# A change to a kernel

A Trainium2 kernel in raw Bass for eight cores. Each change is traced through the code before it is run; then its result is given, and at the end why.

## The inputs

From the reference program:

~~~python
D_MODEL = 1024
BATCH = 1
SEQ = 1024
DEPTH = 1
N_MEM = 256
MLSTM_HEADS = 4
MLSTM_HEAD_DIM = D_MODEL // 8
SB_HEADS = 4
SB_HEAD_DIM = D_MODEL // 16
MEM_HEADS = 4
MEM_HEAD_DIM = D_MODEL // 16
D_MLSTM = MLSTM_HEADS * MLSTM_HEAD_DIM
D_SB = SB_HEADS * SB_HEAD_DIM
D_MEMX = MEM_HEADS * MEM_HEAD_DIM
D_MIX = D_MLSTM + D_SB + D_MEMX
CONV_WIDTH = 4
CHUNK = 128
Q_BLOCK = 128
EPS = 1e-6
SPLIT_SIZES = (D_MLSTM,) * 5 + (MLSTM_HEADS, MLSTM_HEADS) + (D_SB,) * 4 + (D_MEMX,) * 2
D_IN = sum(SPLIT_SIZES)
kernel_name = "hybrid_mlstm_stickbreak_memxattn_layer"
_drawn_inputs = setup_inputs
def setup_inputs(seed: int = 0) -> dict:
    key = jax.random.key(seed)
    ks = jax.random.split(key, 16)
    f32 = jnp.float32
    nrm = lambda k, s: jax.random.normal(k, s, f32)
    return {
        "x": nrm(ks[0], (BATCH, SEQ, D_MODEL)),
        "mem": nrm(ks[1], (BATCH, N_MEM, D_MODEL)),
        "g_pre": 1.0 + 0.05 * nrm(ks[2], (D_MODEL,)),
        "w_in": nrm(ks[3], (D_MODEL, D_IN)) * D_MODEL ** -0.5,
        "conv_w": nrm(ks[4], (CONV_WIDTH, 2 * D_MLSTM)) * CONV_WIDTH ** -0.5,
        "conv_b": 0.01 * nrm(ks[5], (2 * D_MLSTM,)),
        "i_bias": 0.1 * nrm(ks[6], (MLSTM_HEADS,)),
        "f_bias": jnp.linspace(3.0, 6.0, MLSTM_HEADS, dtype=f32) + 0.1 * nrm(ks[7], (MLSTM_HEADS,)),
        "g_mlstm_head": 1.0 + 0.05 * nrm(ks[8], (D_MLSTM,)),
        "g_sb_head": 1.0 + 0.05 * nrm(ks[9], (D_SB,)),
        "g_mem_head": 1.0 + 0.05 * nrm(ks[10], (D_MEMX,)),
        "g_mem": 1.0 + 0.05 * nrm(ks[11], (D_MODEL,)),
        "w_mem_kv": nrm(ks[12], (D_MODEL, 2 * D_MEMX)) * D_MODEL ** -0.5,
        "w_out": nrm(ks[13], (D_MIX, D_MODEL)) * D_MIX ** -0.5,
        "g_post": 1.0 + 0.05 * nrm(ks[14], (D_MODEL,)),
    }
def setup_inputs(seed=0):
    import zlib
    import numpy as np
    out = dict(_drawn_inputs(seed))
    spreads = {}
    factors = {'conv_b': 21.575,
     'i_bias': 200.0,
     'g_mlstm_head': 15.199,
     'g_sb_head': 4.649,
     'g_mem_head': 4.639,
     'g_mem': 3.259}
    for name, (base, spread) in spreads.items():
        noise = np.random.default_rng([zlib.crc32(name.encode()), seed]).standard_normal(out[name].shape)
        drawn = base * np.exp(spread * noise) if base else spread * noise
        out[name] = __import__('jax').numpy.asarray(drawn.astype(out[name].dtype))
    for name, factor in factors.items():
        out[name] = (out[name] * factor).astype(out[name].dtype)
    return out
~~~

## The kernel

This version passes the check below. Parts that the changes do not touch are left out, as marked.

~~~python
from contextlib import ExitStack
import concourse.bass as bass
from concourse import mybir
ALU = mybir.AluOpType
ACT = mybir.ActivationFunctionType
AX_X = mybir.AxisListType.X
F32 = mybir.dt.float32
F32R = mybir.dt.float32r
BF16 = mybir.dt.bfloat16
NCORES = 8
P = 128
S = 1024
D = 1024
KT = D // P
NT = S // P
OWN = NT - 1
PRIOR = S - P
HALF = 512
NM = 256
H = 4
DH = 128
DA = 64
CW = 4
VW = DH + 1
HALO = 4
NQ = P + HALO
EPS = 1e-6
NEG = -1e30
C_QM, C_KM, C_VM, C_OM, C_ZM, C_IF = 0, 512, 1024, 1536, 2048, 2560
C_QS, C_KS, C_VS, C_ZS, C_QC, C_ZC = 2568, 2824, 3080, 3336, 3592, 3848
PT_CW, PT_CB, PT_GPRE, PT_GMEM, PT_GHEAD, N_PT = 0, 32, 40, 48, 56, 64
PW = 256
# ... lines 33 to 40 stand in the diff
             "z_m0": C_ZM, "z_m1": C_ZM + PW}
IN_PANELS = list(PANEL_COL)
# ... lines 43 to 53 stand in the diff
BANK |= {"q_sc": 0, "k_m00": 2, "k_m01": 3, "k_m10": 0, "k_m11": 1, "q_m0": 2, "q_m1": 3}
V_ORDER = [OWN] + list(range(OWN))
BANK |= {f"v_m0_{t}": n % 4 for n, t in enumerate(V_ORDER)}
BANK |= {"q_m2": 0, "q_m3": 1, "k_m20": 2, "k_m21": 3, "z_sc": 0, "k_m30": 2, "k_m31": 3}
BANK |= {f"v_m1_{t}": (1, 0, 2, 3)[n] for n, t in enumerate(V_ORDER[:4])}
BANK |= {"oz0": 1}
BANK |= {f"v_m1_{t}": (0, 2, 3)[n % 3] for n, t in enumerate(V_ORDER[4:])}
BANK |= {"oz1": 1, "out_b": 3, "out_a": 2}
GROUPS = list(BANK)
G = {name: n for n, name in enumerate(GROUPS)}
WARM_UP = 10
LOW = 2 * KT
WEIGHTS_STAY = [(0, i, k) for k in range(KT) for i in range(2)] + [(1, 0, k) for k in range(KT)]
WEIGHTS_MOVE = [(i, 0, k) for k in range(KT) for i in range(2)] + [(0, 1, k) for k in range(KT)]
PASSES = ((0, 0), (1, 0), (0, 1))
CONV = [("k", 0), ("k", 1), ("q", 0), ("q", 1), ("q", 2), ("q", 3), ("k", 2), ("k", 3)]
ROUNDS = [(0, 1), (2, 3), (4, 5), (6,)]
def hybrid_block(nc, x, x_t, gate_in, mem, mem_t, params, w_in, w_vs, w_mem, w_out, g_post, out):
    with ExitStack() as ctx:
        def sem(name):
# ... lines 74 to 109 left out
        panel_at("T", r_t, "wt")
        panel_at("K", r_kst, "wk")
        def home_of(name):
            return "VS" if name == "v_s" else HOME[name]
# ... lines 114 to 125 left out
        mt = place(again(r_kst), "mt", [P, 2, KT, NM], F32R)
        m_raw = place(again(r_kst, KT * NM * 4), "m_raw", [P, KT, NM])
        k_stack = place(again(r_kst), "k_stack", [P, H, S], F32R)
        xr_03 = place(again(r_t), "xr_03", [P, 4, D])
# ... lines 130 to 132 left out
        xr_45 = place(again(r_k), "xr_45", [P, 2, D])
# ... lines 134 to 139 left out
        xr_67 = place(again(r_v[0]), "xr_67", [P, 2, D])
        mraw = place(again(r_v[1]), "mraw", [P, 2, D])
        v_s = place(again(r_v[1]), "v_s", [P, NT, H * DA])
# ... lines 143 to 145 left out
        x_own, gpost = place(q, "x_own", [P, D]), place(q, "gpost", [P, D])
        rs_bc = place(again(r_bc), "rs_bc", [P, S])
        result = place(again(r_bc), "result", [P, D])
# ... lines 149 to 154 left out
        k_c = place(r_c, "k_c", [P, 2, NM])
# ... lines 156 to 167 left out
        rm_bc = place(q, "rm_bc", [P, NM])
# ... lines 169 to 175 left out
        gates = place(r_c, "gates", [P, D])
        r_gate["end"] = r_c["at"]
        q = again(r_gate)
        q_c = place(q, "q_c", [P, 2, P])
# ... lines 180 to 212 left out
        sso = place(r_c, "sso", [P, 2])
        rso = place(r_c, "rso", [P, 1])
        ps = ctx.enter_context(nc.psum_tensor("ps", [P, 8 * HALF], F32))
        def bank(b, n=HALF, off=0, parts=P):
            return ps[0:parts, b * HALF + off:b * HALF + off + n]
# ... lines 218 to 222 left out
        s_raw = {home: sem(f"s_raw_{home}") for home in ("S0", "S1", "S2", "T", "K", "H0", "H1", "H2")}
# ... lines 224 to 226 left out
        sq_act, sq_dve, means_ready, factors_ready, bc_done, bc_ready = (sem(n) for n in (
            "sq_act", "sq_dve", "means_ready", "factors_ready", "bc_done", "bc_ready"))
        norms_ready = sem("norms_ready")
        kc_copied, ks_copied, kc_scaled, ks_scaled, ks_high, ks_lowed = (sem(n) for n in (
            "kc_copied", "ks_copied", "kc_scaled", "ks_scaled", "ks_high", "ks_lowed"))
# ... lines 232 to 234 left out
        pj_done = sem("pj_done")
# ... lines 236 to 254 left out
        out_squared, res_ready = sem("out_squared"), sem("res_ready")
# ... lines 256 to 263 left out
        def release_of(name):
            return bank_free[BANK[name]], sum(BANK[n] == BANK[name] for n in GROUPS[:G[name] + 1])
# ... lines 266 to 280 left out
        def _(sp):
# ... lines 282 to 284 left out
            def panel(name, after=()):
                assert name == PANELS[len(fetched)], name
                before = [n for n in fetched if HOME[n] == HOME[name]]
                fetched.append(name)
                if before and before[-1] in LAST_USE:
                    sp.wait_ge(pj_done, G[LAST_USE[before[-1]]] + 1)
                src = (w_mem[("mem_k", "mem_v").index(name)] if name in ("mem_k", "mem_v") else w_vs if name == "v_s"
                       else w_out[int(name[3])] if name[:3] == "out" else w_in[IN_PANELS.index(name)])
                sp.dma_start(w_raw(name), src).then_inc(s_raw[HOME[name]], 16)
            for n in range(KT // 2):
                ks = slice(2 * n, 2 * n + 2)
                sp.dma_start(w_raw("k_s")[:, ks, :], w_in[IN_PANELS.index("k_s")][:, ks, :]).then_inc(s_ks[n], 16)
                sp.dma_start(x_raw[:, ks, 0:HALF], x_t[0][:, ks, :]).then_inc(s_xt[n], 16)
                if n == 0:
                    sp.dma_start(pt[:, :], params).then_inc(s_par, 16)
            fetched.append("k_s")
            for n in range(KT // 2):
                ks = slice(2 * n, 2 * n + 2)
                sp.dma_start(x_raw[:, ks, HALF:S], x_t[1][:, ks, :]).then_inc(s_xt[KT // 2 + n], 16)
            panel("mem_k")
# ... lines 305 to 312 stand in the diff
            panel("k_m0")
            panel("q_s")
            sp.wait_ge(sq_act, 2)
            sp.wait_ge(sq_dve, 2)
            panel("q_c")
            for h in range(H):
                sp.wait_ge(ks_lowed, h + 1)
                sp.dma_start(head_part(k_stack, h + 1)[:, h, :].bitcast(F32),
                             head_part(ks_low, h)[:, h // 2, :].bitcast(F32)).then_inc(ks_moved[h], 16)
            panel("v_m0")
            panel("q_m0")
            panel("k_m1")
            panel("q_m1")
# ... lines 326 to 334 stand in the diff
            sp.wait_ge(kv_done, len(ROUNDS))
            sp.wait_ge(n_done, 1)
            sp.dma_start(x_own[:, :], x[PRIOR:S, :]).then_inc(s_end, 16)
            sp.dma_start(gpost[:, :], bass.AP(g_post.tensor, 0, [[0, P], [1, D]])).then_inc(s_end, 16)
            panel("out2")
            panel("out3")
            sp.wait_ge(pj_done, G["v_m1_1"] + 1)
            panel("out0")
            sp.wait_ge(pj_done, G["v_m1_3"] + 1)
            panel("out1")
            for half in range(2):
                sp.wait_ge(res_ready, half + 1)
                cs = slice(HALF * half, HALF * half + HALF)
                sp.dma_start(out[:, cs], result[:, cs]).then_inc(s_result, 16)
            sp.wait_ge(s_result, 32)
        @block.gpsimd
        def _(pool):
            chain = Chain(pool, self_pool)
            chain(pool.memset(ident[:, :], 0.0))
            pool.affine_select(out=ident[:, :], in_=ident[:, :], compare_op=ALU.not_equal, fill=1.0, base=0,
# ... lines 355 to 368 left out
            pool.affine_select(out=maskb[:, :], in_=maskb[:, :], compare_op=ALU.is_gt, fill=NEG, base=0,
                               pattern=[[-1, P]], channel_multiplier=1)
            pool.affine_select(out=maskd[:, :], in_=maskd[:, :], compare_op=ALU.is_ge, fill=NEG, base=0,
                               pattern=[[1, P]], channel_multiplier=-1).then_inc(consts_ready, 1)
            lowered = []
            def low(name):
                assert name == LOW_POOL[len(lowered)], name
                lowered.append(name)
                pool.wait_ge(w_hi, HI_ORDER.index(name) + 1)
                raw, hi, lo = w_raw(name), w_part(name, 0), w_part(name, 1)
                for k in range(0, KT, PIECE):
                    ks = slice(k, k + PIECE)
                    ins = pool.tensor_tensor(lo[:, ks, :], raw[:, ks, :], hi[:, ks, :].bitcast(F32), ALU.subtract)
                ins.then_inc(w_lo, 1)
            low("v_s")
            low("k_m0")
            pool.wait_ge(bc_ready, 1)
            pool.wait_ge(ks_copied, 4)
            for m in range(2):
                for n in range(2):
# ... lines 389 to 410 stand in the diff
            low("out2")
            low("out0")
            low("out1")
        @block.tensor
        def _(pe):
            htp, mtp = (ht[:, 0], ht[:, 1]), (mt[:, 0], mt[:, 1])
            def wait_high(name):
                pe.wait_ge(w_hi, HI_ORDER.index(name) + 1)
            def wait_low(name):
                if name in LOW_DVE:
                    pe.wait_ge(w_lo_dve, LOW_DVE.index(name) + 1)
                else:
                    pe.wait_ge(w_lo, LOW_POOL.index(name) + 1)
            def open_group(name):
                before = [n for n in GROUPS[:G[name]] if BANK[n] == BANK[name]]
                if before:
                    pe.wait_ge(*release_of(before[-1]))
                return BANK[name]
            def product(dst, stat, move, passes, panel, first=0, end=3 * KT):
                for n in range(first, end):
# ... lines 431 to 437 left out
            def features(name, panel, a, tok, first=0, end=3 * KT, src=htp):
                if first == 0:
                    open_group(name)
                last = product(bank(BANK[name], tok.stop - tok.start),
                               lambda i, k: w_part(panel, i)[:, k, P * a:P * a + P],
                               lambda j, k: src[j][:, k, tok], WEIGHTS_STAY, panel, first, end)
                if end == 3 * KT:
                    last.then_inc(pj_done, 1)
                return last
            def tokens(name, panels, t, src=htp):
                open_group(name)
                for a, panel in enumerate(panels):
                    n = VSW if panel == "v_s" else PW
                    last = product(bank(BANK[name], n, PW * a), lambda i, k: src[i][:, k, P * t:P * t + P],
                                   lambda j, k: w_part(panel, j)[:, k, 0:n], WEIGHTS_MOVE, panel)
                last.then_inc(pj_done, 1)
            def token_part(name, panel, t, part):
                if part == 0:
                    open_group(name)
                last = product(bank(BANK[name], PW), lambda i, k: htp[i][:, k, P * t:P * t + P],
                               lambda j, k: w_part(panel, j)[:, k, :], WEIGHTS_MOVE, panel, KT * part, KT * part + KT)
                if part == 2:
                    last.then_inc(pj_done, 1)
# ... lines 461 to 466 left out
                for n in range(KT // 2):
                    if half == 0:
                        pe.wait_ge(ks_hi, n + 1)
                    for k in (2 * n, 2 * n + 1):
                        pe.wait_ge(lo_done, KT * half + k + 1)
                        for a in range(2):
                            features(f"k_s{half}{a}", "k_s", a, tok, 2 * k, 2 * k + 2)
                    if n:
                        if half == 0:
                            pe.wait_ge(ks_lo, n)
                        for a in range(2):
                            features(f"k_s{half}{a}", "k_s", a, tok, LOW + 2 * n - 2, LOW + 2 * n)
                if half == 0:
                    pe.wait_ge(ks_lo, KT // 2)
                for a in range(2):
                    features(f"k_s{half}{a}", "k_s", a, tok, LOW + KT - 2)
            pe.wait_ge(m_lo, KT)
            for n in range(2):
                features(f"mem_k{n}", "mem_k", n, slice(0, NM), src=mtp)
            for t in range(2):
# ... lines 487 to 493 stand in the diff
                                         ident[:, :], start=True, stop=True)
                    last.then_inc(bc_done, 1)
            tokens("q_sc", ("q_s", "q_c"), OWN)
            def gate_sums():
                pe.wait_ge(lf_ready, 1)
                pe.wait_ge(consts_ready, 1)
                pe.matmul(bank(7, OWN * H, H), tri[:, 0, :], lf[:, 0:OWN, :], start=True, stop=False,
                          skip_group_check=True)
                pe.matmul(bank(7, OWN * H), ones[:, :], lf_behind[:, :, :], start=False, stop=False,
                          skip_group_check=True)
                pe.matmul(bank(7, H, NT * H), tri[:, 1, :], lf[:, OWN, :], start=False, stop=True,
                          skip_group_check=True).then_inc(sums_done, 1)
            def key_part(a, half, part):
                features(f"k_m{a}{half}", f"k_m{a // 2}", a % 2, slice(HALF * half, HALF * half + HALF), KT * part,
                         KT * part + KT)
            def queries_turned():
                pe.wait_ge(qt_ready, 1)
                pe.wait_ge(bc_ready, 2)
                for m in range(2):
# ... lines 513 to 553 left out
            def sb_values(h):
# ... lines 555 to 557 left out
                for t in range(NT):
                    last = pe.matmul(bank(7, DA, DA * h), share_of(h)[:, P * t:P * t + P],
                                     v_s[:, t, DA * h:DA * h + DA], start=(t == 0), stop=(t == NT - 1))
                last.then_inc(av_done, 1)
            def own_queries(m):
# ... lines 563 to 572 left out
                last.then_inc(pj_done, 1)
            def mem_scores():
# ... lines 575 to 577 left out
                for h in range(H):
                    last = pe.matmul(bank(4 + h % 2, NM, NM * (h // 2)), head_part(q_c, h)[:, h // 2, :],
                                     head_part(k_c, h)[:, h // 2, :], start=True, stop=True)
# ... lines 581 to 599 left out
            def own_scores(p):
# ... lines 601 to 607 left out
                for n, h in enumerate((2 * p, 2 * p + 1)):
# ... lines 609 to 622 left out
            def turn_keys(p, r):
# ... lines 624 to 631 left out
                for j, t in enumerate(ROUNDS[r]):
# ... lines 633 to 636 left out
            def add_state(p, r):
# ... lines 638 to 642 left out
                for j, t in enumerate(ROUNDS[r]):
# ... lines 644 to 734 left out
            tokens("z_sc", ("z_s", "z_c"), OWN)
# ... lines 736 to 743 left out
            tokens("oz0", ("o_m0", "z_m0"), OWN)
# ... lines 745 to 760 left out
            tokens_of = lambda a, panel, first, end: product(
                bank(BANK["oz1"], PW, PW * a), lambda i, k: htp[i][:, k, PRIOR:S],
                lambda j, k: w_part(panel, j)[:, k, :], WEIGHTS_MOVE, panel, first, end)
            tokens_of(0, "o_m1", 0, LOW)
            inter(1)
            tokens_of(0, "o_m1", LOW, 3 * KT)
            tokens_of(1, "z_m1", 0, 3 * KT).then_inc(pj_done, 1)
            def y_part(k, i):
                return yt_sc[i][:, k - H, :] if k >= H else yt_m[k // 2][i][:, k % 2, :]
            def output_b(ks, first, last_of_all):
                for k in ks:
                    for n, (i, j) in enumerate(PASSES):
                        for a, panel in enumerate(("out2", "out3")):
                            ins = pe.matmul(bank(BANK["out_b"], PW, PW * a), y_part(k, i), w_part(panel, j)[:, k, :],
                                            start=(first and k == ks[0] and n == 0 and a == 0),
                                            stop=(last_of_all and k == ks[-1] and n == 2 and a == 1),
                                            skip_group_check=True)
                return ins
            def output_a(ks, first, last_of_all):
                for k in ks:
                    for n, (i, j) in enumerate(PASSES):
                        ins = pe.matmul(bank(BANK["out_a"]), y_part(k, i), htp[j][:, k, 0:HALF],
                                        start=(first and k == ks[0] and n == 0),
                                        stop=(last_of_all and k == ks[-1] and n == 2))
                return ins
            early = [4, 5, 6, 7, 0, 1]
            pe.wait_ge(yt_high, 2)
            pe.wait_ge(yt_low, 2)
            open_group("out_a")
            wait_low("out1")
# ... lines 791 to 798 stand in the diff
            output_a([2, 3], False, True).then_inc(pj_done, 1)
        @block.scalar
        def _(act):
            chain = Chain(act, self_act)
            def func(dst, src, f, **kwargs):
                return act.activation(dst, src, f, **kwargs)
            act.preload_act_table_set("natural_log_exp_and_others")
            raised = []
            def high(name):
                assert name == HI_ORDER[len(raised)], name
                raised.append(name)
                act.wait_ge(s_raw[HOME[name]], 16 * sum(HOME[n] == HOME[name] and n != "k_s"
                                                        for n in PANELS[:PANELS.index(name) + 1]))
                func(w_part(name, 0), w_raw(name), ACT.Copy).then_inc(w_hi, 1)
            def x_high(half, n):
                tok = slice(HALF * half, HALF * half + HALF)
                act.wait_ge(s_xt[KT // 2 * half + n], 16)
                for k in (2 * n, 2 * n + 1):
                    func(ht[:, 0, k, tok], x_raw[:, k, tok], ACT.Copy, scale=pt[:, PT_GPRE + k:PT_GPRE + k + 1]
                         ).then_inc(hi_done, 1)
            def copy_group(name, dst, n, copied, count):
                act.wait_ge(pj_done, G[name] + 1)
                func(dst, bank(BANK[name], n), ACT.Copy).then_inc(copied, 1)
                act.wait_ge(copied, count)
                act.sem_inc(bank_free[BANK[name]], 1)
            def squares(src, t):
                chain(func(ps[:, 4 * HALF:6 * HALF], src, ACT.Square, accum_out=ssx[:, t:t + 1]))
                act.sem_inc(sq_act, 1)
            act.wait_ge(s_par, 16)
            for n in range(KT // 2):
                act.wait_ge(s_ks[n], 16)
                ks = slice(2 * n, 2 * n + 2)
                func(w_part("k_s", 0)[:, ks, :], w_raw("k_s")[:, ks, :], ACT.Copy).then_inc(ks_hi, 1)
                x_high(0, n)
            for n in range(KT // 2):
                x_high(1, n)
            high("mem_k")
            act.wait_ge(s_mt, 16)
            for k in range(KT):
                func(mt[:, 0, k, :], m_raw[:, k, :], ACT.Copy, scale=pt[:, PT_GMEM + k:PT_GMEM + k + 1]
                     ).then_inc(m_hi, 1)
            for a in range(2):
                copy_group(f"k_s0{a}", k_s[:, a, 0:HALF], HALF, ks_copied, a + 1)
            high("mem_v")
            for a in range(2):
                copy_group(f"k_s1{a}", k_s[:, a, HALF:S], HALF, ks_copied, a + 3)
# ... lines 845 to 855 stand in the diff
            squares(mraw[:, 0, :], NT)
            for n in range(2):
                copy_group(f"mem_v{n}", v_c[:, n, :], NM, kc_copied, n + 3)
            act.wait_ge(means_ready, 1)
            chain(func(rsx[:, :], rsx[:, :], ACT.Ln))
            func(rsx[:, :], rsx[:, :], ACT.Exp, scale=-0.5).then_inc(factors_ready, 1)
            high("k_m0")
            high("q_s")
            act.wait_ge(bc_done, 1)
            func(rs_bc[:, :], ps[:, 4 * HALF:6 * HALF], ACT.Copy).then_inc(bc_ready, 1)
            func(rm_bc[:, :], bank(6, NM), ACT.Copy).then_inc(bc_ready, 1)
            high("q_c")
            for h in range(H):
                act.wait_ge(ks_scaled, h // 2 + 1)
                func(head_part(k_stack, h)[:, h, :], head_part(k_s, h)[:, h // 2, :], ACT.Copy).then_inc(ks_high, 1)
            act.wait_ge(fabs_ready, 1)
            chain(func(fabs[:, :, :], fabs[:, :, :], ACT.Exp, scale=-1.0))
            func(fabs[:, :, :], fabs[:, :, :], ACT.Ln, bias=onec[:, :]).then_inc(fsoft, 1)
            own_rs = rsx[:, OWN:OWN + 1]
            act.wait_ge(pj_done, G["q_sc"] + 1)
            b = BANK["q_sc"]
            for i in range(2):
                func(q_twice[:, :, i, :], bank(b, PW).rearrange("p (h e) -> p h e", h=H), ACT.Copy, scale=own_rs)
            func(sq[:, 0:PW], bank(b, PW, PW), ACT.Copy, scale=own_rs).then_inc(qt_ready, 1)
# ... lines 880 to 883 left out
            func(q_c[:, :, :].rearrange("p m t -> p (m t)"), bank(4, PW), ACT.Copy).then_inc(q_ready, 1)
            high("v_m0")
            act.wait_ge(mx_ready, 1)
            for h in range(H):
                at_max = 2 * (h % 2) + h // 2
                c = func(pc[:, NM * h:NM * h + NM], bank(4 + h % 2, NM, NM * (h // 2)), ACT.Exp,
                         bias=nmx[:, at_max:at_max + 1], scale=DA ** -0.5, accum_out=sums[:, h:h + 1])
# ... lines 891 to 894 left out
            for h in range(H):
                c = func(dm[:, h, :], dm[:, h, :], ACT.Exp, bias=cols[:, NT + 1, h:h + 1])
            c.then_inc(d_ready, 1)
            act.preload_act_table_set("sigmoid_and_others")
            def conv_first(kind, a):
                src, first, dst, c = conv_tile(kind, a)
                act.wait_ge(cv_scaled, conv_no(kind, a))
                func(dst, src[:, first:], ACT.Identity, bias=pt[:, PT_CB + c:PT_CB + c + 1],
                     scale=pt[:, PT_CW + 3 * KT + c:PT_CW + 3 * KT + c + 1]).then_inc(cv_first, 1)
# ... lines 904 to 908 left out
            def sb_keep(h):
# ... lines 910 to 912 left out
                func(keep_of(h)[:, :], z, ACT.Sigmoid, scale=-(DA ** -0.5)).then_inc(k_ready, 1)
            def sb_beta(h):
                if h:
                    act.wait_ge(t_done, 2 * h)
                func(beta[:, :], z, ACT.Sigmoid, scale=DA ** -0.5).then_inc(b_ready, 1)
            def copy_values(p, n, t):
                name = f"v_m{p}_{t}"
                act.wait_ge(pj_done, G[name] + 1)
                func(v_m[p][:, t, :, 0:DH], bank(BANK[name], PW).rearrange("p (h e) -> p h e", h=2), ACT.Copy,
                     scale=rsx[:, t:t + 1]).then_inc(v_ready[p], 1)
                act.wait_ge(v_ready[p], n + 1)
                act.sem_inc(bank_free[BANK[name]], 1)
# ... lines 925 to 927 left out
            def norm_factors(n, cs):
                act.preload_act_table_set("natural_log_exp_and_others")
                act.wait_ge(means_ready, n + 1)
                chain(func(means[:, cs], means[:, cs], ACT.Ln))
                func(means[:, cs], means[:, cs], ACT.Exp, scale=-0.5).then_inc(norms_ready, 1)
            def turned_high(n, dst, width, first):
                act.wait_ge(yt_done, n)
                for m in range(width // P):
                    c = func(dst[0][:, m, :], bank(6, P, P * m), ACT.Copy,
                             scale=pt[:, PT_GHEAD + first + m:PT_GHEAD + first + m + 1])
                c.then_inc(yt_high, 1)
            sb_keep(0)
            sb_beta(0)
            turned_shares(0)
            sb_keep(1)
            turned_shares(1)
            high("q_m0")
            sb_beta(1)
            sb_keep(2)
            conv_first("k", 0)
            sb_beta(2)
            sb_keep(3)
            sb_beta(3)
            conv_sigmoid("k", 0)
            conv_first("k", 1)
            act.wait_ge(mem_sums_done, 1)
            for n, t in enumerate(V_ORDER[:2]):
                copy_values(0, n, t)
            conv_sigmoid("k", 1)
# ... lines 957 to 970 stand in the diff
            high("v_m1")
            conv_first("q", 2)
# ... lines 973 to 979 stand in the diff
            conv_sigmoid("k", 2)
            norm_factors(1, slice(0, 2 * H + 2))
            act.preload_act_table_set("sigmoid_and_others")
            high("z_m0")
            high("o_m1")
            conv_first("k", 3)
            copy_values(1, 0, V_ORDER[0])
            turned_high(1, yt_sc, HALF, H)
            copy_values(1, 1, V_ORDER[1])
            conv_sigmoid("k", 3)
            for n, t in enumerate(V_ORDER[2:4]):
                copy_values(1, n + 2, t)
            high("z_m1")
            def gate_sigmoid(p):
                act.wait_ge(pj_done, G[f"oz{p}"] + 1)
                if p:
                    act.wait_ge(z_gated, 1)
                func(og[:, :], bank(BANK[f"oz{p}"]), ACT.Sigmoid, scale=own_rs).then_inc(oz_sig, 1)
            gate_sigmoid(0)
            copy_values(1, 4, V_ORDER[4])
            high("out2")
            copy_values(1, 5, V_ORDER[5])
            high("out3")
            turned_high(2, yt_m[0], PW, 0)
            copy_values(1, 6, V_ORDER[6])
            high("out0")
            copy_values(1, 7, V_ORDER[7])
            high("out1")
# ... lines 1008 to 1018 stand in the diff
            chain = Chain(dve, self_dve)
            def squares(src, t):
                chain(dve.scalar_tensor_tensor(out=ps[:, 6 * HALF:8 * HALF], in0=src, scalar=1.0, in1=src, op0=ALU.mult,
                                               op1=ALU.mult, accum_out=ssx[:, t:t + 1]))
                dve.sem_inc(sq_dve, 1)
            def x_low(half, n):
                tok = slice(HALF * half, HALF * half + HALF)
                for k in (2 * n, 2 * n + 1):
                    dve.wait_ge(hi_done, KT * half + k + 1)
                    dve.scalar_tensor_tensor(out=ht[:, 1, k, tok], in0=x_raw[:, k, tok],
                                             scalar=pt[:, PT_GPRE + k:PT_GPRE + k + 1],
                                             in1=ht[:, 0, k, tok].bitcast(F32), op0=ALU.mult, op1=ALU.subtract
                                             ).then_inc(lo_done, 1)
            lowered = []
            def low(name):
                assert name == LOW_DVE[len(lowered)], name
                lowered.append(name)
                dve.wait_ge(w_hi, HI_ORDER.index(name) + 1)
                dve.tensor_tensor(w_part(name, 1), w_raw(name), w_part(name, 0).bitcast(F32), ALU.subtract
                                  ).then_inc(w_lo_dve, 1)
# ... lines 1039 to 1047 left out
            low("mem_k")
# ... lines 1049 to 1053 left out
            low("mem_v")
            dve.wait_ge(ident_ready, 1)
            dve.tensor_copy(sel[:, :, :], ident[0:H, 0:H].unsqueeze(2).broadcast_to([H, H, P]))
            dve.wait_ge(s_x[0], 16)
            dve.wait_ge(warm_ready, 1)
            squares(xr_03[:, 1, :], 1)
            squares(xr_03[:, 3, :], 3)
            dve.wait_ge(s_x[1], 16)
            squares(xr_45[:, 1, :], 5)
            dve.wait_ge(s_x[2], 16)
            squares(xr_67[:, 1, :], 7)
            dve.wait_ge(s_mem, 16)
            squares(mraw[:, 1, :], NT + 1)
            dve.wait_ge(sq_act, 5)
            dve.tensor_scalar(rsx[:, :], ssx[:, :], 1.0 / D, EPS, ALU.mult, ALU.add).then_inc(means_ready, 1)
            dve.wait_ge(factors_ready, 1)
            def low_part_of_keys(h):
                dve.wait_ge(ks_high, h + 1)
                dve.tensor_tensor(head_part(ks_low, h)[:, h // 2, :], head_part(k_s, h)[:, h // 2, :],
                                  head_part(k_stack, h)[:, h, :].bitcast(F32), ALU.subtract).then_inc(ks_lowed, 1)
            for t in range(NT):
                dve.wait_ge(pj_done, G[f"v_s{t}"] + 1)
                b = BANK[f"v_s{t}"]
# ... lines 1077 to 1082 stand in the diff
            def per_head(t):
                return t.unsqueeze(2).broadcast_to([P, NT, H])
            dve.wait_ge(s_gate, 16)
            chain(dve.tensor_tensor(gt[:, :, :], gt[:, :, :], gbias.unsqueeze(1).broadcast_to([P, NT, 2 * H]), ALU.add))
            i_pre, f_pre = gt[:, :, 0:H], gt[:, :, H:2 * H]
            dve.scalar_tensor_tensor(out=fabs[:, :, :], in0=f_pre, scalar=-1.0, in1=f_pre, op0=ALU.mult, op1=ALU.max
                                     ).then_inc(fabs_ready, 1)
            chain(dve.tensor_scalar(okneg[:, :], ok, -1.0, -NEG, ALU.add, ALU.mult))
            chain(dve.tensor_tensor(la[:, :, :], i_pre, per_head(ok), ALU.mult))
            chain(dve.tensor_tensor(la[:, :, :], la[:, :, :], per_head(okneg[:, :]), ALU.add))
            dve.wait_ge(fsoft, 1)
            chain(dve.scalar_tensor_tensor(out=lf[:, :, :], in0=f_pre, scalar=0.0, in1=fabs[:, :, :], op0=ALU.min,
                                           op1=ALU.subtract))
            chain(dve.tensor_tensor(lf[:, :, :], lf[:, :, :], per_head(ok), ALU.mult))
            dve.wait_ge(consts_ready, 1)
            for h in range(H):
                ins = dve.tensor_tensor_scan(lf_behind[:, ::-1, h], ones[:, 0:OWN], lf[:, OWN - 1::-1, h], 0.0,
                                             ALU.mult, ALU.add)
            ins.then_inc(lf_ready, 1)
            dve.wait_ge(sums_done, 1)
            prior = la[:, 0:OWN, :]
            chain(dve.tensor_tensor(prior, prior, bank(7, OWN * H, H).rearrange("p (t h) -> p t h", h=H), ALU.add))
# ... lines 1105 to 1129 left out
            dve.tensor_tensor(dm[:, :, :], bank(7).rearrange("p (h t) -> p h t", h=H),
                              maskd[:, :].unsqueeze(1).broadcast_to([P, H, P]), ALU.add).then_inc(dm_masked, 1)
            def conv_scale(kind, a):
                src = conv_tile(kind, a)[0]
                if kind == "q":
                    b = BANK[f"q_m{a}"]
                    dve.wait_ge(pj_done, G[f"q_m{a}"] + 1)
                    chain(dve.tensor_copy(q_lo[:, :], bank(b, NQ, NQ)))
                    chain(dve.tensor_tensor(src, bank(b, NQ), q_lo[:, :], ALU.add))
                    dve.sem_inc(bank_free[b], 1)
                    dve.tensor_tensor(src, src, rs_bc[:, PRIOR - HALO:S], ALU.mult).then_inc(cv_scaled, 1)
                else:
                    b = BANK[f"k_m{a}0"]
                    dve.wait_ge(pj_done, G[f"k_m{a}1"] + 1)
# ... lines 1144 to 1147 left out
            def conv_taps(kind, a):
# ... lines 1149 to 1151 left out
                for j in (2, 1, 0):
# ... lines 1153 to 1155 left out
                    ins = dve.scalar_tensor_tensor(out=o, in0=src[:, max(first - back, 0):width - back], scalar=w,
                                                   in1=o, op0=ALU.mult, op1=ALU.add)
# ... lines 1158 to 1214 left out
            chain(dve.tensor_reduce(ss8[:, :], ob, AX_X, ALU.add))
            chain(dve.tensor_tensor(ss8[:, :], ss8[:, :], r8[:, :], ALU.mult))
            chain(dve.tensor_tensor(ss8[:, :], ss8[:, :], r8[:, :], ALU.mult))
            chain(dve.tensor_scalar(ss8[:, :], ss8[:, :], 1.0 / DA, EPS, ALU.mult, ALU.add))
# ... lines 1219 to 1245 left out
            def pair_sums(p):
                hs = slice(2 * p, 2 * p + 2)
                dve.wait_ge(inter_done, p + 1)
                for n in range(2):
                    h = 2 * p + n
                    ins = dve.scalar_tensor_tensor(out=ns[:, h, :], in0=bank(7, VW, VW * n),
                                                   scalar=cols[:, OWN, h:h + 1], in1=ns[:, h, :], op0=ALU.mult,
                                                   op1=ALU.add)
# ... lines 1254 to 1261 left out
                chain(dve.tensor_reduce(ss4[:, hs], y3, AX_X, ALU.add))
                chain(dve.tensor_tensor(ss4[:, hs], ss4[:, hs], r4[:, hs], ALU.mult))
                chain(dve.tensor_tensor(ss4[:, hs], ss4[:, hs], r4[:, hs], ALU.mult))
                dve.tensor_scalar(ss4[:, hs], ss4[:, hs], 1.0 / DH, EPS, ALU.mult, ALU.add).then_inc(means_ready, 1)
# ... lines 1266 to 1269 left out
            def gate_pair(p):
                b = BANK[f"oz{p}"]
# ... lines 1272 to 1311 left out
            chain(dve.scalar_tensor_tensor(out=gates[:, HALF:D], in0=bank(BANK["z_sc"]), scalar=own_rs,
                                           in1=gates[:, HALF:D], op0=ALU.mult, op1=ALU.mult))
            dve.sem_inc(bank_free[BANK["z_sc"]], 1)
# ... lines 1315 to 1320 left out
            dve.tensor_tensor(gates[:, HALF:D], gates[:, HALF:D], os_[:, :, :].rearrange("p h e -> p (h e)"), ALU.mult
                              ).then_inc(y_sc, 1)
            conv_scale("k", 3)
            conv_taps("k", 3)
            dve.memset(v_m[1][:, :, :, DH:VW], 1.0).then_inc(ones_set, 1)
            conv_gate("k", 3)
            turned_low(1, yt_sc, HALF, H)
            weighted_keys(1, 0)
            gate_pair(0)
            pair_factors(0)
            pair_out(0)
            weighted_keys(1, 1)
            weighted_keys(1, 2)
            turned_low(2, yt_m[0], PW, 0)
            weighted_keys(1, 3)
            decayed_scores(1)
            low("out3")
            first_values(1)
            state_copy(1)
            pair_sums(1)
            gate_pair(1)
            pair_factors(1)
# ... lines 1343 to 1354 stand in the diff
                dve.scalar_tensor_tensor(out=result[:, cs], in0=result[:, cs], scalar=rso[:, :], in1=x_own[:, cs],
                                         op0=ALU.mult, op1=ALU.add).then_inc(res_ready, 1)
def kernel(**inputs):
    import numpy as np
    import concourse.bacc as bacc
    from concourse.bass_utils import run_bass_kernel_spmd
    nc = bacc.Bacc("TRN2", target_bir_lowering=False, num_devices=1)
    f32 = mybir.dt.float32
    whole = np.ascontiguousarray
    def panels(w, cols, n):
        return whole(np.stack([w.reshape(KT, P, w.shape[1])[:, :, c:c + n].transpose(1, 0, 2) for c in cols]))
    def columns(a):
        return a.reshape(-1, P).T
    x = whole(inputs["x"])[0]
    mem = whole(inputs["mem"])[0]
    w_in = inputs["w_in"]
    g_head = np.concatenate([inputs[n] for n in ("g_mlstm_head", "g_sb_head", "g_mem_head")])
    w_vs = np.concatenate([panels(w_in, [C_VS], PW)[0], panels(w_in, [C_IF], GW)[0]], axis=2)
    shared = {
        "in_mem": mem,
        "in_mem_t": whole(mem.T.reshape(KT, P, NM).transpose(1, 0, 2)),
# ... lines 1376 to 1380 left out
        "in_w_out": panels(inputs["w_out"], range(0, D, PW), PW),
        "in_g_post": whole(inputs["g_post"]),
    }
    bias = np.concatenate([inputs["i_bias"], inputs["f_bias"]])
    maps = []
    for c in range(NCORES):
        own_x = np.zeros((S, D), x.dtype)
# ... lines 1388 to 1390 left out
        gate_in[:, NT:] = bias
        turned = own_x.T.reshape(KT, P, 2, HALF).transpose(2, 1, 0, 3)
# ... lines 1393 to 1396 left out
    args.append(nc.dram_tensor("out", (P, D), f32, kind="ExternalOutput").ap())
# ... lines 1398 to 1400 left out
~~~

## The check

Each version is built for the chip and then run in the instruction-level simulator with its race detector on. The run must end, and the outputs must be finite and agree with the reference within bounds. A version can fail by a data race, a semaphore race, a deadlock, NaN or inf, wrong values, a read of memory that it has not written, or a refusal by the build. The simulator fills memory that was never written with NaN and refuses most reads of bytes that still belong to an earlier tile.

## Change 1, to the kernel above

~~~diff
--- before.py
+++ after.py
@@ -33,8 +33,8 @@
 GW = 2 * H
 VSW = PW + GW
 HOME = {"k_s": "S0", "mem_k": "S1", "mem_v": "S2", "v_s": "S0", "k_m0": "S1", "q_s": "S2", "q_c": "T", "v_m0": "S0",
-        "q_m0": "S2", "k_m1": "S1", "q_m1": "S2", "z_c": "K", "o_m0": "T", "v_m1": "S0", "z_s": "S2", "z_m0": "K",
-        "o_m1": "S2", "z_m1": "S1", "out2": "T", "out3": "K", "out0": "H0", "out1": "H1"}
+        "q_m0": "S2", "k_m1": "S1", "q_m1": "S2", "z_c": "K", "z_s": "T", "v_m1": "S0", "o_m0": "S2", "z_m0": "K",
+        "o_m1": "T", "z_m1": "S1", "out2": "S2", "out3": "K", "out0": "H0", "out1": "H1"}
 PANELS = list(HOME)
 PANEL_COL = {"k_s": C_KS, "q_s": C_QS, "q_c": C_QC, "k_m0": C_KM, "k_m1": C_KM + PW, "q_m0": C_QM, "q_m1": C_QM + PW,
              "z_s": C_ZS, "z_c": C_ZC, "v_m0": C_VM, "v_m1": C_VM + PW, "o_m0": C_OM, "o_m1": C_OM + PW,
@@ -43,11 +43,11 @@
 LAST_USE = {"k_s": "k_s11", "mem_k": "mem_k1", "mem_v": "mem_v1", "v_s": "v_s7", "k_m0": "k_m11", "q_s": "q_sc",
             "q_m0": "q_m1", "v_m0": "v_m0_6", "k_m1": "k_m31", "q_m1": "q_m3", "z_s": "z_sc", "z_c": "z_sc",
             "o_m0": "oz0", "z_m0": "oz0"}
-HI_ORDER = ["mem_k", "mem_v", "v_s", "k_m0", "q_s", "q_c", "v_m0", "q_m0", "k_m1", "z_c", "q_m1", "o_m0", "v_m1",
-            "z_s", "z_m0", "o_m1", "z_m1", "out2", "out3", "out0", "out1"]
-LOW_POOL = ["v_s", "k_m0", "q_s", "q_c", "v_m0", "q_m0", "k_m1", "z_c", "q_m1", "o_m0", "v_m1", "z_s", "z_m0", "o_m1",
+HI_ORDER = ["mem_k", "mem_v", "v_s", "k_m0", "q_s", "q_c", "v_m0", "q_m0", "k_m1", "q_m1", "z_c", "z_s", "v_m1",
+            "o_m0", "z_m0", "o_m1", "z_m1", "out2", "out3", "out0", "out1"]
+LOW_POOL = ["v_s", "k_m0", "q_c", "v_m0", "q_m0", "k_m1", "q_m1", "z_c", "z_s", "v_m1", "o_m0", "z_m0", "o_m1",
             "z_m1", "out2", "out0", "out1"]
-LOW_DVE = ["mem_k", "mem_v", "out3"]
+LOW_DVE = ["mem_k", "mem_v", "q_s", "out3"]
 PIECE = 2
 BANK = {"k_s00": 0, "k_s01": 1, "k_s10": 2, "k_s11": 3, "mem_k0": 0, "mem_k1": 1, "mem_v0": 2, "mem_v1": 3}
 BANK |= {f"v_s{t}": t % 4 for t in range(NT)}
@@ -305,8 +305,8 @@
             sp.dma_start(m_raw[:, :, :], mem_t).then_inc(s_mt, 16)
             panel("mem_v")
             sp.dma_start(xr_03[:, :, :], x3[:, 0:4, :]).then_inc(s_x[0], 16)
+            panel("v_s")
             sp.dma_start(xr_45[:, :, :], x3[:, 4:6, :]).then_inc(s_x[1], 16)
-            panel("v_s")
             sp.dma_start(xr_67[:, :, :], x3[:, 6:8, :]).then_inc(s_x[2], 16)
             sp.dma_start(mraw[:, :, :], mem3).then_inc(s_mem, 16)
             sp.dma_start(gate_par[:, :], gate_in).then_inc(s_gate, 16)
@@ -326,9 +326,9 @@
             sp.wait_ge(z_done, H)
             panel("z_c")
             sp.wait_ge(av_done, H)
+            panel("z_s")
+            panel("v_m1")
             panel("o_m0")
-            panel("v_m1")
-            panel("z_s")
             panel("z_m0")
             panel("o_m1")
             panel("z_m1")
@@ -389,22 +389,21 @@
                     ks = slice(HALF * n, HALF * n + HALF)
                     ins = pool.tensor_tensor(k_s[:, m, ks], k_s[:, m, ks], rs_bc[:, ks], ALU.mult)
                 ins.then_inc(ks_scaled, 1)
+            low("q_c")
             pool.wait_ge(bc_ready, 2)
             pool.wait_ge(factors_ready, 1)
             pool.wait_ge(kc_copied, 4)
             pool.tensor_tensor(k_c[:, :, :], k_c[:, :, :], rm_bc[:, :].unsqueeze(1).broadcast_to([P, 2, NM]), ALU.mult)
             pool.tensor_tensor(v_c[:, :, :], v_c[:, :, :], rsx[:, NT:NT + 2].unsqueeze(2).broadcast_to([P, 2, H * DA]),
                                ALU.mult).then_inc(kc_scaled, 1)
-            low("q_s")
-            low("q_c")
             low("v_m0")
             low("q_m0")
             low("k_m1")
+            low("q_m1")
             low("z_c")
-            low("q_m1")
+            low("z_s")
+            low("v_m1")
             low("o_m0")
-            low("v_m1")
-            low("z_s")
             low("z_m0")
             low("o_m1")
             low("z_m1")
@@ -487,7 +486,7 @@
                 tokens(f"mem_v{t}", ("mem_v",), t, mtp)
             for t in range(NT):
                 tokens(f"v_s{t}", ("v_s",), t)
-                if t == 3:
+                if t == 2:
                     pe.wait_ge(factors_ready, 1)
                     for m in range(NT + 2):
                         last = pe.matmul(bank(4 + m // 4, P, P * (m % 4)), rsx[:, m:m + 1].broadcast_to([P, P]),
@@ -791,8 +790,9 @@
             output_a(early, True, False)
             open_group("out_b")
             wait_low("out3")
-            output_b(early, True, False)
+            output_b(early[:4], True, False)
             turn_m(1)
+            output_b(early[4:], False, False)
             pe.wait_ge(yt_high, 3)
             pe.wait_ge(yt_low, 3)
             output_b([2, 3], False, True).then_inc(pj_done, 1)
@@ -845,11 +845,11 @@
             act.wait_ge(s_x[0], 16)
             squares(xr_03[:, 0, :], 0)
             squares(xr_03[:, 2, :], 2)
+            for n in range(2):
+                copy_group(f"mem_k{n}", k_c[:, n, :], NM, kc_copied, n + 1)
             high("v_s")
             act.wait_ge(s_x[1], 16)
             squares(xr_45[:, 0, :], 4)
-            for n in range(2):
-                copy_group(f"mem_k{n}", k_c[:, n, :], NM, kc_copied, n + 1)
             act.wait_ge(s_x[2], 16)
             squares(xr_67[:, 0, :], 6)
             act.wait_ge(s_mem, 16)
@@ -957,14 +957,14 @@
             high("k_m1")
             for n, t in enumerate(V_ORDER[2:4]):
                 copy_values(0, n + 2, t)
+            high("q_m1")
             high("z_c")
-            high("q_m1")
             for n, t in enumerate(V_ORDER[4:6]):
                 copy_values(0, n + 4, t)
             conv_first("q", 0)
             conv_first("q", 1)
             copy_values(0, 6, V_ORDER[6])
-            high("o_m0")
+            high("z_s")
             copy_values(0, 7, V_ORDER[7])
             conv_sigmoid("q", 0)
             conv_sigmoid("q", 1)
@@ -973,7 +973,7 @@
             conv_first("q", 3)
             conv_sigmoid("q", 2)
             conv_sigmoid("q", 3)
-            high("z_s")
+            high("o_m0")
             conv_first("k", 2)
             act.wait_ge(pj_done, G["z_sc"] + 1)
             func(gates[:, HALF:D], bank(BANK["z_sc"]), ACT.Sigmoid, scale=own_rs).then_inc(zsc_sig, 1)
@@ -1008,11 +1008,13 @@
             gate_sigmoid(1)
             norm_factors(2, slice(2 * H + 2, 3 * H))
             turned_high(3, yt_m[1], PW, 2)
-            for n, name in enumerate(("out_b", "out_a")):
-                act.wait_ge(pj_done, G[name] + 1)
-                func(bank(4 + n), bank(BANK[name]), ACT.Square, accum_out=sso[:, n:n + 1]).then_inc(out_squared, 1)
+            act.wait_ge(pj_done, G["out_b"] + 1)
+            func(bank(4), bank(BANK["out_b"]), ACT.Square, accum_out=sso[:, 0:1]).then_inc(out_squared, 1)
+            act.wait_ge(pj_done, G["out_a"] + 1)
+            func(bank(5), bank(BANK["out_a"]), ACT.Square, accum_out=sso[:, 1:2]).then_inc(out_squared, 1)
+            act.wait_ge(out_squared, 2)
             act.wait_ge(means_ready, 4)
-            chain(func(rso[:, :], rso[:, :], ACT.Ln))
+            chain(func(rso[:, :], sso[:, 1:2], ACT.Ln, scale=1.0 / D, bias=sso[:, 0:1]))
             func(rso[:, :], rso[:, :], ACT.Exp, scale=-0.5).then_inc(norms_ready, 1)
         @block.vector
         def _(dve):
@@ -1077,6 +1079,8 @@
                 dve.tensor_scalar(gt[:, t, :], bank(b, GW, PW), rsx[:, t:t + 1], None, ALU.mult)
                 chain(dve.tensor_scalar(v_s[:, t, :], bank(b, PW), rsx[:, t:t + 1], None, ALU.mult))
                 dve.sem_inc(bank_free[b], 1)
+                if t == 2:
+                    low("q_s")
                 if t in (5, 6):
                     low_part_of_keys(2 * (t - 5))
                     low_part_of_keys(2 * (t - 5) + 1)
@@ -1343,12 +1347,12 @@
             pair_out(1)
             turned_low(3, yt_m[1], PW, 2)
             dve.wait_ge(s_end, 32)
+            dve.wait_ge(out_squared, 1)
+            dve.tensor_scalar(sso[:, 0:1], sso[:, 0:1], 1.0 / D, EPS, ALU.mult, ALU.add).then_inc(means_ready, 1)
             for n, (name, first) in enumerate((("out_b", HALF), ("out_a", 0))):
                 dve.wait_ge(out_squared, n + 1)
                 chain(dve.tensor_tensor(result[:, first:first + HALF], bank(BANK[name]), gpost[:, first:first + HALF],
                                         ALU.mult))
-            chain(dve.tensor_tensor(rso[:, :], sso[:, 0:1], sso[:, 1:2], ALU.add))
-            dve.tensor_scalar(rso[:, :], rso[:, :], 1.0 / D, EPS, ALU.mult, ALU.add).then_inc(means_ready, 1)
             dve.wait_ge(norms_ready, 3)
             for half in range(2):
                 cs = slice(HALF * half, HALF * half + HALF)
~~~

### Trace

Step 1. The hunks in order.
- HOME: `z_s` to T, `o_m0` to S2, `o_m1` to T, `out2` to S2; panel order becomes q_m1, z_c, z_s, v_m1, o_m0.
- HI_ORDER, LOW_POOL and LOW_DVE are reordered; `q_s` goes from Pool to DVE.
- SP: `panel("v_s")` precedes the xr_45 load; z_s, v_m1, o_m0 is the new order.
- Pool: `low("q_c")` moves before the k_c scaling; other lows are reordered.
- PE: the broadcast of factors into banks 4 to 6 comes at t == 2; `output_b` is split around `turn_m(1)`.
- ACT: mem_k copies come before `high("v_s")`; highs are reordered; the final norm takes sso[:, 0:1] as bias.
- DVE: `low("q_s")` after t == 2; the mean of the out_b half is formed early in sso.

Step 2. Do the order asserts hold? SP calls after k_s: mem_k, mem_v, v_s, k_m0, q_s, q_c, v_m0, q_m0, k_m1, q_m1, z_c, z_s, v_m1, o_m0, z_m0, o_m1, z_m1, out2, out3, out0, out1. That equals list(HOME). ACT highs run k_m1, q_m1, z_c, z_s, v_m1, o_m0, z_m0, o_m1, z_m1, out2 and on, which equals HI_ORDER. Pool: v_s, k_m0, q_c, v_m0, q_m0, k_m1, q_m1, z_c, z_s, v_m1, o_m0, z_m0, o_m1, z_m1, out2, out0, out1, equal to LOW_POOL. DVE: mem_k, mem_v, q_s, out3. All four agree.

Step 3. Is a home overwritten while live? T holds q_c, z_s, o_m1. `q_c` has no LAST_USE, so the z_s DMA leans on `sp.wait_ge(av_done, H)`. The stick-breaking values of `sb_values` come after `tokens("q_sc", ...)` in use of that product's queries, and PE matmuls complete in program order, so q_c has been read. Its raw was read by Pool before PE could pass its low wait. o_m1 then waits for z_sc through LAST_USE["z_s"]. S2 holds mem_v, q_s, q_m0, q_m1, o_m0, out2: o_m0 waits for q_m3, out2 for oz0. K holds z_c, z_m0, out3 with z_sc and oz0. S0 holds k_s, v_s, v_m0, v_m1, with v_m1 waiting for `v_m0_6`, the last of V_ORDER. Every transition has a wait. Other tensors over S2 late in the kernel would be in lines left out.

Step 4. Do the load counts match? `high` waits 16 times the number of panels in that home, without k_s. T: q_c 16, z_s 32, o_m1 48. S2: o_m0 80, out2 96. S0: v_s 16, v_m0 32, v_m1 48. Each load is issued only after the former panel of that home was consumed, so no two loads share one semaphore in flight.

Step 5. Could SP stall in a cycle? z_s needs av_done 4, exactly where o_m0 stood; ACT's `high("z_s")` sits where `high("o_m0")` was. v_m1 needs v_m0_6: n = 7, bank 3, whose earlier owner is n = 3, copied by ACT before `high("q_m1")`. That high needs only group q_m1, which precedes the values. o_m0 needs q_m3; ACT reaches `high("o_m0")` after the q conv, while k_m20 and k_m21 use k_m1, already loaded. z_sc wants z_s and z_c, both issued earlier. oz0 comes after the first four v_m1 groups and wants o_m0 and z_m0; z_m0 waits for z_sc, which is earlier in GROUPS. No cycle appears.

Step 6. Early part: v_s now holds SP until k_s11 finishes. k_s11 needs x_t, k_s and the banks 0 to 3 at first use; none comes from xr_45. ACT then waits for mem_k0 and mem_k1, which need m_lo and DVE's `low("mem_k")`, ahead of DVE's squares. The bank 0 and 1 releases come from ACT's k_s00 and k_s01 copies, earlier on its queue. The copies write k_c in r_c with kc_copied 1 and 2, then mem_v with 3 and 4. Counts hold.

Step 7. Broadcast at t == 2: the matmuls write banks 4, 5 and 6 (m from 0 to 9). ACT squares used 4 and 5, DVE squares 6 and 7. `factors_ready` follows `means_ready`, which follows DVE's own chained squares and `sq_act` 5, so the banks are idle. ACT needs v_s loaded and mem_v done before the factors, both possible with PE at v_s2: v_s0 to v_s2 take banks 0, 1, 2, released by the copies of mem_k0, mem_k1 and mem_v0. DVE drains v_s only after factors_ready and is not needed for these three. It closes.

Step 8. `low("q_s")` on DVE after t == 2 waits w_hi 5. ACT does k_m0 and q_s right after factors_ready, before bc_done. The k_m0 load needs mem_k1 and q_s needs mem_v1, both earlier. PE meanwhile can go to v_s6, which needs v_s2's release, done before the low. PE waits on w_lo_dve 3 for q_s, and q_m0 overwrites S2 only after q_sc. Raw, hi and lo are SBUF operands of the same partitions, so the Trainium skill's VectorE quadrant hazard does not arise.

Step 9. Pool's `low("q_c")` waits for ACT's `high("q_c")`, which precedes ACT's ks_scaled waits and needs T free: sq_act 2 and sq_dve 2. ks_scaled is incremented before it. The k_c scaling is only later.

Step 10. Split output: `output_b(early[:4], True, False)` runs k = 4 to 7 with start only at k 4, n 0, a 0. `turn_m(1)` writes its transposes for bank 6, as `turned_high` reads `bank(6, ...)`. Does a start there clear out_b? The PSUM page ("PSUM — Partial Sum Buffer") of the Trainium skill limits the clear to the bank written, and out_b is bank 3. The second call runs k = 0, 1 with start False, and [2, 3] stops. The sum is intact. yt_m[1] may now be written while k = 0, 1 are read; those reads name yt_m[0] and out2/out3. The placement of yt_m is left out. turn_m(1) waits on DVE work, which waits on `low("out3")` and nothing of output_b, so no cycle.

Step 11. Final norm. ACT Square of out_b fills sso0, out_squared 1. DVE makes sso0/D + EPS and raises means_ready to 4 (rsx 1, pairs 2 and 3). ACT fills sso1, a separate column, waits out_squared 2 for its own write and means_ready 4, then Ln(sso1/D + sso0). That is the log of (sso0 + sso1)/D + EPS. The chain orders Exp, norms_ready reaches 3. Can DVE's in-place write meet ACT's accumulation? `dve.wait_ge(out_squared, 1)` orders it. DVE's read of bank 3 runs beside ACT's bank 2 to 5; DVE reads bank 2 only after out_squared 2. Bias as [P, 1] with immediate scale is legal for ScalarE.

Step 12. Forecast: no fault is found. The riskiest new access is the z_s load into T over q_c, which has no LAST_USE; `sp.wait_ge(av_done, H)` closes it. The remaining doubt is unseen aliasing around S2 and yt_m. The version should pass.

Verdict before the run: it passes the check (chance of passing: 88 in 100).

### Result

The version passed the check. It also gave the right result on a Trainium2 chip.

## Why change 1 passed

A near version failed with a data race:

~~~text
RaceCondition: Single-core race (core 0)
READ(sso_149) without proper synchronization with prior op WRITE(sso_149) which is DVE instruction #219, but this READ is only synchronized with DVE instructions through #218.
Prior Instruction I-2979 : DVE TensorScalarPtr wait:S[out_squared]>=1 out=[dt.float32@sso_149_set:[[2, 128], [1, 1]]] in=[dt.float32@sso_149_set:[[2, 128], [1, 1]], 0.0009765625, 0.000001] op0=AluOpType.mult reverse0=False op1=AluOpType.add reverse1=False apply_transpose=False is_tensor_scalar_addr=False is_scalar_tensor_tensor=False is_tensor_tensor_scan=False negate_second_output=False  update:S[means_ready]++1
[cut]
~~~

From that version to this one:

~~~diff
--- before.py
+++ after.py
@@ -1014,5 +1014,5 @@
             func(bank(5), bank(BANK["out_a"]), ACT.Square, accum_out=sso[:, 1:2]).then_inc(out_squared, 1)
             act.wait_ge(out_squared, 2)
-            act.wait_ge(means_ready, 3)
+            act.wait_ge(means_ready, 4)
             chain(func(rso[:, :], sso[:, 1:2], ACT.Ln, scale=1.0 / D, bias=sso[:, 0:1]))
             func(rso[:, :], rso[:, :], ACT.Exp, scale=-0.5).then_inc(norms_ready, 1)
~~~

The place that the near version broke is the new final norm. ACT's `Ln` now takes `bias=sso[:, 0:1]`, a cell that DVE rewrites in place to sum/D + EPS and announces on `means_ready`. Three increments come earlier in this kernel: the one for `rsx`, then one from each of the two `pair_sums`. ACT already meets 2 and 3 in `norm_factors(1, ...)` and `norm_factors(2, ...)`. Only `act.wait_ge(means_ready, 4)` therefore names the new write.

The near version waited for 3, which is satisfied before the rewrite. `act.wait_ge(out_squared, 2)` covers ACT's own squares, not DVE. The message fits: the prior op is DVE's TensorScalarPtr on `sso`, multiplying by 0.0009765625 (1/1024) and adding 0.000001, with the update of `means_ready`, and the READ was ordered only through DVE #218, not #219. The reading instruction is cut from the message. In the printed code the only read of `sso` on another engine is ACT's `Ln`, and the one changed line is the wait in front of it.

In the other direction, DVE waits for `out_squared` 1 before the rewrite, and ACT's second sum goes to column 1. The rule comes from the code's counts and the message: a wait protects a write only if it names a count that is not reached before that write. With that wait, `Ln` takes the logarithm of (sso0 + sso1)/D + EPS, where sso0 and sso1 are the two sums of squares.

The trace in hindsight. The forecast was right. Step 11 decided it: its count, `rsx` 1, pairs 2 and 3, the new mean 4, recounts correctly, and it is the dependence that the near version broke. Step 12 ranked the z_s load into T as riskier, while the near run failed at `sso`. Steps 3, 10 and 12 rested partly on left-out lines: the bodies behind `av_done`, `turn_m`, and the placements of S2 and `yt_m`. The simulator pass settles those aliasing and deadlock doubts for this run in the checker, and the chip gave the right result.

To carry over. When a change moves an in-place rewrite under a semaphore that already counts earlier events, recount every increment and check that the reader on the other engine waits for at least the rewrite's own count.
